# A change to a kernel

A Trainium2 kernel in raw Bass. Each change is traced through the code before it is run; then its result is given, and at the end why.

## The inputs

From the reference program:

~~~python
D_MODEL = 1024
BATCH = 1
SEQ = 256
DEPTH = 2
CHUNK = 64
N_EVEN = (DEPTH + 1) // 2
N_ODD = DEPTH // 2
EPS = 1e-6
ADA_SCALE = 0.5
MIX_WIDTH = D_MODEL
POOL_WIDTH = MIX_WIDTH // 2
POOL_WINDOWS = (2, 4, 8, 16)
N_POOL = len(POOL_WINDOWS)
POOL_GROUP = POOL_WIDTH // N_POOL
S5_WIDTH = MIX_WIDTH - POOL_WIDTH
S5_GROUP = 16
S5_GROUPS = S5_WIDTH // S5_GROUP
S5_STATE = 64
S5_DT_MIN = 1e-3
S5_DT_MAX = 1e-1
M2_INNER = 2 * D_MODEL
M2_HEADDIM = 64
M2_HEADS = M2_INNER // M2_HEADDIM
M2_GROUPS = 8
M2_HPG = M2_HEADS // M2_GROUPS
M2_STATE = 128
M2_CONV = 4
M2_BC = M2_GROUPS * M2_STATE
M2_CONV_DIM = M2_INNER + 2 * M2_BC
M2_PROJ = M2_INNER + M2_CONV_DIM + M2_HEADS
M2_DT_MIN = 1e-3
M2_DT_MAX = 1e-1
FFN_HIDDEN = 2816
N_EXPERTS = 8
TOP_K = 2
EXPERT_HIDDEN = 3584
kernel_name = "hybrid_pool_s5_ssd_moe_streaming_trunk"
~~~

The reference program's inputs, by name, type and shape:

~~~text
x: float32 [1, 256, 1024]
c: float32 [1, 1024]
ada_w: float32 [2, 1024, 6144]
ada_b: float32 [2, 6144]
norm_g: float32 [2, 4, 1024]
mix_w_in: float32 [1, 1024, 1024]
pool_w: float32 [1, 4, 128, 128]
pool_scale: float32 [1, 512]
s5_lam_re: float32 [1, 32, 64]
s5_lam_im: float32 [1, 32, 64]
s5_log_step: float32 [1, 32]
s5_b_re: float32 [1, 32, 64, 16]
s5_b_im: float32 [1, 32, 64, 16]
s5_c_re: float32 [1, 32, 16, 64]
s5_c_im: float32 [1, 32, 16, 64]
s5_d: float32 [1, 512]
s5_w_glu: float32 [1, 512, 512]
mix_w_out: float32 [1, 1024, 1024]
ffn_w_gate: float32 [1, 1024, 2816]
ffn_w_up: float32 [1, 1024, 2816]
ffn_w_down: float32 [1, 2816, 1024]
m2_w_in: float32 [1, 1024, 6176]
m2_conv_w: float32 [1, 4, 4096]
m2_conv_b: float32 [1, 4096]
m2_dt_bias: float32 [1, 32]
m2_a_log: float32 [1, 32]
m2_d: float32 [1, 32]
m2_norm_g: float32 [1, 2048]
m2_w_out: float32 [1, 2048, 1024]
moe_w_router: float32 [1, 1024, 8]
moe_b_router: float32 [1, 8]
moe_w_gate: float32 [1, 8, 1024, 3584]
moe_w_up: float32 [1, 8, 1024, 3584]
moe_w_down: float32 [1, 8, 3584, 1024]
~~~

## The kernel

This version passes the check below. Parts that the changes do not touch are left out, as marked.

~~~python
from contextlib import ExitStack
import concourse.bass as bass
from concourse import mybir
ALU = mybir.AluOpType
ACT = mybir.ActivationFunctionType
AX = mybir.AxisListType
F32 = mybir.dt.float32
I32 = mybir.dt.int32
P = 128
D = 1024
KC = D // P
TOK = 256
NB = TOK // P
EPS = 1e-6
HALF = 512
NADA = 6 * D // HALF
POOL_WINDOWS = (2, 4, 8, 16)
NQ = 16
# ... lines 19 to 26 left out
TILE = 4096
S5_SLOTS = 4
L1_SLOTS = 6
ROUND = 12582912.0
TWO_PI = 6.283185
# ... lines 32 to 38 stand in the diff
        tiles.append((kind, n, slot))
    head = [("ada0", n) for n in range(4)] + [("mixin", 1), ("mixin", 0)]
    head += [("ada0", n) for n in range(4, NADA)] + [("glu", 0), ("mixout", 0), ("mixout", 1)]
    for n, (kind, i) in enumerate(head):
        put(kind, i, n % S5_SLOTS)
# ... lines 44 to 52 left out
    for n, (kind, i) in enumerate(ffn):
        put(kind, i, (n + 4) % RING)
    l1 = [("xbc", n) for n in range(8)] + [("z", n) for n in range(4)] + [("m2out", n) for n in range(4)]
    for n, (kind, i) in enumerate(l1):
# ... lines 57 to 60 left out
AT = {(kind, n): i for i, (kind, n, _) in enumerate(TILES)}
# ... lines 62 to 65 left out
LAST_SLOT6 = max(i for i, t in enumerate(TILES) if t[2] == 6)
# ... lines 67 to 69 left out
for _i, (_k, _n, _s) in enumerate(TILES):
# ... lines 71 to 89 left out
def hybrid_trunk(nc, a, out):
    with ExitStack() as ctx:
# ... lines 92 to 95 left out
        ps = [ctx.enter_context(nc.psum_tensor(f"bank{i}", [P, HALF], F32)) for i in range(8)]
        ring = sb("ring", [P, RING, TILE])
        x = sb("x", [P, NB, D])
        ident = sb("ident", [P, P])
        tri_after = sb("tri_after", [P, 2, P])
        tri, after = tri_after[:, 0], tri_after[:, 1]
        ones = sb("ones", [P, P])
        slot_iota = sb("slot_iota", [P, P])
        earlier = sb("earlier", [P, NE, NE])
        cols = sb("cols", [P, 3, P])
        mod = sb("mod", [P, 2, 6, KC])
        mod_flat = mod[:, :, :, :].rearrange("p l v k -> p (l v k)")
# ... lines 108 to 125 left out
        def area(at, *shape):
            n = 1
            for s in shape:
                n *= s
            assert at + n <= ARENA, (at, n)
            v = arena[:, at:at + n]
            if len(shape) == 1:
                return v
            names = "abcd"[:len(shape)]
            return v.rearrange(f"p ({' '.join(names)}) -> p {' '.join(names)}",
                               **{k: s for k, s in zip(names, shape)})
        def slot(s, *shape):
            n = 1
            for k in shape:
                n *= k
            names = "abcd"[:len(shape)]
            return ring[:, s, 0:n].rearrange(f"p ({' '.join(names)}) -> p {' '.join(names)}",
                                             **{k: v for k, v in zip(names, shape)})
# ... lines 144 to 153 left out
        def bank(i, *shape):
            n = 1
            for k in shape:
                n *= k
            names = "abcd"[:len(shape)]
            return ps[i][:, 0:n].rearrange(f"p ({' '.join(names)}) -> p {' '.join(names)}",
                                           **{k: v for k, v in zip(names, shape)})
        lam_re, lam_im = cols[:, 0, 96:112], cols[:, 0, 112:128]
        C_PSCALE, C_S5D, C_M2G, C_CONVB, C_C = 64, 68, 72, 88, 120
        def norm_col(layer, i):
# ... lines 164 to 177 stand in the diff
        ys = area(12288, 4, TOK)
        b_raw, bb = area(10240, 2, NQ, 16), area(10752, 2, NQ, 16)
        c_raw = area(12288, 2, 4, P)
        grow = area(13312, D)
        modparts = area(13312, HALF), area(18944, HALF)
# ... lines 183 to 195 stand in the diff
        STEP, LRSTEP, MAG, LR, TAU, PA, FR, FI, PB, PC, INV, SIN1 = range(12)
        prm = hd[:, 0:3].rearrange("p a b c -> p (a b c)").rearrange("p (r q) -> p r q", q=NQ)
        log_step = prm[:, FR:FI + 1].rearrange("p a q -> p (a q)")
        act_f = area(2048, 2, 4, TOK)
# ... lines 200 to 202 left out
        bc = slot(6, 2, NG, TOK)
# ... lines 204 to 222 left out
        slots_flat = cols[:, 2, 0:(2 * NE + 1) * NB * 3]
        slots_of = cols[:, 2, 0:2 * NE * NB * 3].rearrange("p (q e b i) -> p q e b i", q=2, e=NE, b=NB)
        slots = cols[:, 2, 102:108].rearrange("p (b i) -> p b i", b=NB)
# ... lines 226 to 241 left out
        names = """small_in x_dec_in step_dec_in s5_in c_in pw_dec_in l1_in consts t_iota rows_turned cols_ready cT_zero c_ready
            ada_copied ada_turned ada_summed mod_ready inv_ready band_ready
            step_exp step_ready mag_ready inv_tail turn_ready turn_sin tab_ready tab_sin bx_zero bx_ready b_turned bt_ready c_turned ct_zero ct_ready
            xn_ready turned hT_low hT_high gs_ready u_mm u_ready pool_mm pool_in_ready pool_out_mm pool_out
            bu_mm z_ready neg_ready q_ready y_mm yskip ys_ready glu_mm glu_sig yT_ready gg_ready grow_mm grow_ready
# ... lines 247 to 261 left out
            def inc(self, ins, name):
                ins.then_inc(s[name], 1)
                self.n[name] = self.n.get(name, 0) + 1
# ... lines 265 to 312 left out
        def _(sp):
            def part(w, n, total):
# ... lines 315 to 318 left out
            sources = {
                "ada0": lambda n: part(a["ada_w"][0], n, 6 * D), "ada1": lambda n: part(a["ada_w"][1], n, 6 * D),
                "mixin": lambda n: part(a["mix_w_in"][0], n, D), "mixout": lambda n: part(a["mix_w_out"][0], n, D),
                "glu": lambda n: (w_cols(a["s5_w_glu"][0], 0, HALF), 4, HALF),
                "gate": lambda n: part(a["ffn_w_gate"][0], n, FFN), "up": lambda n: part(a["ffn_w_up"][0], n, FFN),
# ... lines 324 to 330 left out
            def small(dst, src):
                sp.dma_start(dst, src).then_inc(s["small_in"], 16)
# ... lines 333 to 342 left out
            for i, (kind, n, sl) in enumerate(TILES):
                src, k, w = sources[kind](n)
                if LAST_USER[i] is not None:
                    sp.wait_ge(s["tile_used"], LAST_USER[i] + 1)
                elif sl == 3:
                    sp.wait_ge(s["rows_turned"], 1)
                elif sl in (4, 5):
# ... lines 350 to 356 stand in the diff
                        for h in range(2):
                            sp.dma_start(c_raw[:, j, :, 64 * h:64 * h + 64],
                                         a[c_name][0].rearrange("(m g) h n -> (g h) m n", m=4)).then_inc(s["c_in"], 16)
                    sp.dma_start(pw, a["pool_w"][0].rearrange("g p n -> p g n")).then_inc(s["pw_dec_in"], 16)
                if (kind, n) == ("ada0", NADA - 1):
                    sp.dma_start(dtw[:, :, :], w_cols(a["m2_w_in"][0], INNER + 4096, HEADS)).then_inc(s["l1_in"], 16)
                    sp.dma_start(rw[:, :, :], w_cols(a["moe_w_router"][0], 0, NE)).then_inc(s["l1_in"], 16)
                    at = 0
                    for b_name, wide in (("m2_dt_bias", HEADS), ("m2_a_log", HEADS), ("m2_d", HEADS), ("moe_b_router", NE)):
                        sp.dma_start(bro[:, at:at + wide], a[b_name].broadcast_to([P, wide])).then_inc(s["l1_in"], 16)
# ... lines 367 to 371 left out
            def load_expert(one, ready, place):
                for what, t, m in ORDER:
                    for h in range(m):
# ... lines 375 to 377 left out
                        if what == "d":
                            dst = piece(at, 1, 2 * D) if m == 4 else piece(at, 2, D)
                            src = wd_pairs[one, :, t * 4 + h:t * 4 + h + 1, :] if m == 4 \
                                else wd[one, :, t * 8 + 2 * h:t * 8 + 2 * h + 2, :]
                        elif m == 4:
                            dst = piece(at, 2, D)
                            src = (wg if what == "g" else wu)[one, :, 2 * h:2 * h + 2, t * D:(t + 1) * D]
                        else:
                            dst = piece(at, 4, HALF)
                            src = (wg if what == "g" else wu)[one, :, 4 * h:4 * h + 4, t * D:t * D + HALF]
                        sp.dma_start(dst, src.rearrange("e p k n -> p (e k) n")).then_inc(piece_full[at], 16)
            def first_pass_ready(n):
                if n < PIECES0:
                    sp.wait_ge(s["tile_used"], MOE0 + n // 2 - RING + 1)
                elif n < PIECES:
                    sp.wait_ge(s["x_ready"], 6)
                else:
                    sp.wait_ge(s["tile_used"], MOE0 + n - PIECES + 1)
            for e in range(NE):
                load_expert(slice(e, e + 1), lambda j: first_pass_ready(e * ITEM + j),
                            lambda j: (e * ITEM + j) % PIECES)
            sp.wait_ge(s["cnt_ready"], 1)
            with sp.register("sp_items") as items:
                sp.reg_mov(items, NE)
                over = sp.value_load(cnt[0:1, 16:17])
                with sp.If(over > 0):
                    sp.wait_ge(s["tile_used"], MOE0 + NE * ITEM)
                    with sp.Fori(0, NE) as e:
                        n = sp.value_load(cnt[0:1, bass.ds(e + NE, 1)])
                        with sp.If(n > 0):
                            k = sp.snap(items)
                            load_expert(bass.ds(e, 1),
                                        lambda j: sp.wait_ge(s["tile_used"], k * ITEM + (MOE0 + j - PIECES0 + 1)),
                                        lambda j: j % PIECES0)
                            sp.reg_add(items, items, 1)
            for b in range(NB):
                sp.wait_ge(s["final"], b + 1)
                sp.dma_start(out[0, b * P:(b + 1) * P, :], x[:, b, :]).then_inc(s["stored"], 16)
            sp.wait_ge(s["stored"], 16 * NB)
        @block.gpsimd
        def _(pool):
            c = Counted(pool)
            g = nc.gpsimd
            for dst, v, op, pattern, cm in (
                    (ident[:, :], 0.0, ALU.not_equal, [[-1, P]], 1), (tri[:, :], 1.0, ALU.is_ge, [[1, P]], -1),
                    (after[:, :], 1.0, ALU.is_gt, [[-1, P]], 1),
                    (earlier[:, :, :], 1.0, ALU.is_gt, [[1, NE], [-1, NE]], 0)):
                c.then(g.memset(dst, v), "consts")
                c.inc(g.affine_select(out=dst, in_=dst, compare_op=op, fill=1.0 if op == ALU.not_equal else 0.0,
# ... lines 427 to 433 left out
            for i, win in enumerate(POOL_WINDOWS):
                c.inc(g.memset(inv_cnt[:, i, 16:TOK], 1.0 / win), "inv_tail")
            c.inc(g.memset(ct, 0.0), "ct_zero")
            c.inc(g.memset(bx, 0.0), "bx_zero")
            for i, win in enumerate(POOL_WINDOWS):
                b = band[:, i]
# ... lines 440 to 447 left out
            for b in range(NB):
                v = band[:, :, b, b * P:(b + 1) * P]
                c.then(g.tensor_tensor(v, v, ident[:, :].unsqueeze(1).broadcast_to([P, 4, P]), ALU.subtract), "band_ready")
            pool.wait_ge(s["tab_sin"], 2)
            for q in range(NQ):
# ... lines 453 to 464 stand in the diff
            pool.wait_ge(s["l1_in"], 96)
            for n in range(NB * NG):
                blk, grp = n // NG, n % NG
                if n >= 2:
                    pool.wait_ge(s["y_ready"], n - 1)
                src = xs[:, blk, TOK * grp:TOK * grp + TOK].rearrange("p (j c) -> p j c", j=4)
                for dst, v in ((xdt, hd[:, DT, blk, 4 * grp:4 * grp + 4]),
                               (xd, bro[:, 2 * HEADS + 4 * grp:2 * HEADS + 4 * grp + 4])):
                    c.inc(g.tensor_tensor(dst[:, n % 2].rearrange("p (j c) -> p j c", j=4), src,
# ... lines 474 to 489 left out
        def _(act):
            c = Counted(act)
            f = nc.scalar.activation
            def load(dst, src, name):
                act.dma_start(dst, src).then_inc(s[name], 16)
            load(x[:, :, :], a["x"][0].rearrange("(b p) d -> p b d", p=P), "x_dec_in")
            load(log_step, a["s5_log_step"].broadcast_to([P, 2 * NQ]), "step_dec_in")
            for i, n in enumerate(("s5_b_re", "s5_b_im")):
                load(b_raw[:, i], a[n][0].rearrange("(q g) n h -> (g n) q h", g=2), "s5_in")
            def ada(i):
# ... lines 500 to 502 left out
                c.inc(f(modparts[i // NADA], ps[6][:, :], ACT.Copy), "ada_copied")
# ... lines 504 to 509 left out
            def y_squares(n, base=0, prescale=None):
                f(sqrt_table[:, n - 1:n], eps[:, 0:1], ACT.Sqrt)
                for k, i in enumerate(OUT_ORDER[n - 1]):
# ... lines 513 to 521 left out
            def hT_high(n, n_mod, shift, dst=hT):
                act.wait_ge(s["turned"], n)
                act.wait_ge(s["gs_ready"], n)
                act.wait_ge(s["mod_ready"], n_mod)
                for kc in range(KC // 2, KC):
                    c.inc(f(dst[:, kc], bank(kc // 2, 2, TOK)[:, kc % 2], ACT.Identity, bias=shift[:, kc:kc + 1],
                            scale=gs[:, kc:kc + 1]), "hT_high")
            def grow_rows(n, dst, base=4):
                act.wait_ge(s["grow_mm"], n)
                for h in range(2):
                    c.inc(f(dst[:, HALF * h:HALF * h + HALF], ps[base + h][:, :], ACT.Copy), "grow_ready")
# ... lines 533 to 536 left out
            c.inc(f(cT[:, :, 0], cols[:, 1, C_C:C_C + KC], ACT.Silu), "c_ready")
            act.wait_ge(s["step_dec_in"], 16)
            for h in range(2):
                rows_h = slice(64 * h, 64 * h + 64)
                c.inc(f(prm[rows_h, STEP], log_step[rows_h, h:2 * NQ:2], ACT.Exp), "step_exp")
            act.wait_ge(s["step_ready"], 1)
            c.inc(f(prm[:, MAG], prm[:, LRSTEP], ACT.Exp), "mag_ready")
            ada(0)
            act.wait_ge(s["turn_ready"], 1)
            for row in (SIN1, PB):
# ... lines 547 to 560 stand in the diff
                qs = slice(half * NQ // 2, (half + 1) * NQ // 2)
                for k in range(2):
                    if k:
                        c.inc(f(tables[:, 1, qs], tables[:, 1, qs], ACT.Sin, bias=quarter_turn[:, 0:1], scale=-TWO_PI), "tab_sin")
                    else:
                        c.inc(f(tables[:, 0, qs], tables[:, 0, qs], ACT.Sin, scale=TWO_PI), "tab_sin")
# ... lines 567 to 574 stand in the diff
            act.wait_ge(s["ct_zero"], 1)
            for h in range(2):
                for j in range(4):
# ... lines 578 to 584 stand in the diff
                act.wait_ge(s["pool_mm"], i + 1)
                c.inc(f(pool_in[:, i % 2], ps[i % 2][:, 0:TOK], ACT.Copy), "pool_in_ready")
            def pool_scaled(i):
                act.wait_ge(s["pool_out_mm"], i + 1)
                c.inc(f(yT[:, i], ps[i % 2][:, TOK:HALF], ACT.Copy,
                        scale=cols[:, 1, C_PSCALE + i:C_PSCALE + i + 1]), "pool_out")
            def gelu(m):
                act.wait_ge(s["yskip"], m + 1)
                c.inc(f(ys[:, m], ys[:, m], ACT.Gelu_apprx_tanh), "ys_ready")
            def negate(q):
                act.wait_ge(s["z_ready"], 2 * q + 1)
                if q >= 2:
                    act.wait_ge(s["q_ready"], 2 * (q - 1))
                c.inc(f(zz[q % 2][:, 2], zz[q % 2][:, 0], ACT.Copy, scale=-1.0), "neg_ready")
# ... lines 599 to 612 stand in the diff
                    gelu((q - 6) // 4)
            negate(NQ - 1)
            gelu(3)
            for m in range(4):
                act.wait_ge(s["glu_mm"], m + 1)
                c.inc(f(uT[:, m], ps[m][:, 0:TOK], ACT.Sigmoid), "glu_sig")
            act.wait_ge(s["ada_turned"], NADA)
            grow_rows(1, grow)
            act.wait_ge(s["q_ready"], 2 * NQ)
# ... lines 622 to 626 left out
            hT_high(2, 2, mod[:, 0, 3])
# ... lines 628 to 639 left out
            hT_high(3, 3, mod[:, 1, 0])
# ... lines 641 to 645 left out
            def xs_copy(m):
                act.wait_ge(s["xs_turned"], 2 * m + 2)
                c.inc(f(xs[:, :, 2 * P * m:2 * P * (m + 1)], bank(4 + m % 2, NB, 2 * P), ACT.Copy), "xs_ready")
# ... lines 649 to 654 left out
            for n in range(32):
                act.wait_ge(s["conv_done"], n + 1)
                if n < 16:
                    if n >= 2:
                        act.wait_ge(s["xs_turned"], n - 1)
                    dst = xsT[:, n % 2]
                else:
                    if n == 16:
                        act.wait_ge(s["tile_used"], LAST_SLOT6 + 1)
                    dst = bc[:, n // 8 - 2, n % 8]
                c.inc(f(dst, conv[:, n % 2], ACT.Silu), "silu_done")
                if n == 4:
                    act.wait_ge(s["cs_mm"], 1)
                    act.wait_ge(s["ada_turned"], turn_of(2 * NADA - 1) + 1)
                    c.then(f(csrow, ps[6][0:NB * HEADS, 2 * P:3 * P], ACT.Copy), "act_step")
# ... lines 670 to 673 left out
                if n in (21, 25):
                    h = (n - 21) // 4
                    act.wait_ge(s["b_turned1"], 4 * h + 4)
                    c.inc(f(btok[:, 4 * h:4 * h + 4], bank(4 + h, 4, P), ACT.Copy), "btok_ready")
# ... lines 678 to 744 left out
        def _(dve):
            c = Counted(dve)
            v = nc.vector
            tt, ts, stt = v.tensor_tensor, v.tensor_scalar, v.scalar_tensor_tensor
# ... lines 749 to 774 left out
            def scale_cols(n, n_mod, scale, g):
                dve.wait_ge(s["mod_ready"], n_mod)
                if n > 1:
                    dve.wait_ge(s["hT_high"], 4 * (n - 1))
                c.then(stt(gs[:, :], scale, 1.0, g, ALU.add, ALU.mult), "gs_ready")
            def hT_low(n, shift, dst=hT):
                dve.wait_ge(s["turned"], n)
                for kc in range(KC // 2):
                    c.inc(ts(dst[:, kc], bank(kc // 2, 2, TOK)[:, kc % 2], gs[:, kc:kc + 1], shift[:, kc:kc + 1],
                             ALU.mult, ALU.add), "hT_low")
            def gate_cols(n, gate, g):
                dve.wait_ge(s["mod_ready"], c.n["mod_ready"])
# ... lines 787 to 789 left out
            def residual(n, n_sq, n_root, rows_, base=0, prescaled=False):
                def finish(b):
                    col = slice(2 + b, 3 + b)
# ... lines 793 to 797 left out
                    c.inc(stt(x[:, b], tmp[:, b], rst[:, col], x[:, b], ALU.mult, ALU.add), "x_ready")
                dve.wait_ge(s["grow_ready"], 2 * n)
                for k, i in enumerate(OUT_ORDER[n - 1]):
# ... lines 801 to 805 left out
                    at = slice(HALF * (i % 2), HALF * (i % 2) + HALF)
# ... lines 807 to 818 left out
            c.then(v.tensor_copy(cols[:, :, :], bank(0, 3, P)), "cols_ready")
            c.then(ts(prm[:, LR], lam_re, -1e-4, None, ALU.min), step)
            dve.wait_ge(s["t_iota"], 1)
            for i, win in enumerate(POOL_WINDOWS):
# ... lines 823 to 834 left out
            c.inc(stt(prm[:, PB], prm[:, TAU], 0.25, prm[:, PB], ALU.add, ALU.subtract), "turn_ready")
# ... lines 836 to 844 left out
            for dst, p1, p2, op in ((FR, PA, PB, ALU.add), (FI, PB, PA, ALU.subtract)):
                c.then(tt(prm[:, dst], prm[:, p1], prm[:, LR], ALU.mult), step)
                c.then(tt(prm[:, PC], prm[:, p2], lam_im, ALU.mult), step)
                c.then(tt(prm[:, dst], prm[:, dst], prm[:, PC], op), step)
                c.then(tt(prm[:, dst], prm[:, dst], prm[:, INV], ALU.mult), step)
            dve.wait_ge(s["s5_in"], 32)
            fr = prm[:, FR].unsqueeze(2).broadcast_to([P, NQ, 16])
            fi = prm[:, FI].unsqueeze(2).broadcast_to([P, NQ, 16])
            for dst, other, op in ((0, 1, ALU.subtract), (1, 0, ALU.add)):
                c.then(tt(bb[:, dst], b_raw[:, dst], fr, ALU.mult), step)
                c.then(tt(bb_tmp, b_raw[:, other], fi, ALU.mult), step)
                c.then(tt(bb[:, dst], bb[:, dst], bb_tmp, op), step)
            dve.wait_ge(s["bx_zero"], 1)
# ... lines 858 to 864 stand in the diff
                tS, tC = tables[:, 0, qs], tables[:, 1, qs]
                for q in range(quarter * NQ // 4, (quarter + 1) * NQ // 4):
                    c.inc(ts(tables[:, 0, q], t_row, prm[:, TAU, q:q + 1], None, ALU.mult), step)
                dve.wait_ge(s[step], c.n[step])
                c.then(ts(tC, tS, ROUND, -ROUND, ALU.add, ALU.add), step)
                c.then(tt(tS, tS, tC, ALU.subtract), step)
                c.inc(stt(tC, tS, -1.0, tS, ALU.mult, ALU.max), "tab_ready" if quarter % 2 else step)
            table_turns(0)
            mods(0, 4)
            scale_cols(1, 1, mod[:, 0, 1], norm_col(0, 0))
            hT_low(1, mod[:, 0, 0])
            table_turns(1)
# ... lines 877 to 893 stand in the diff
                c.then(tt(bu[:, 1], t[:, 0], bu[:, 1], ALU.subtract), step)
                if q >= 2:
                    dve.wait_ge(s["q_ready"], 2 * (q - 1))
                for k in range(2):
                    c.inc(v.tensor_tensor_scan(zz[q % 2][:, k], prm[:, MAG, q:q + 1].broadcast_to([P, TOK]), bu[:, k],
                                               0.0, ALU.mult, ALU.add), "z_ready")
                if q in (6, 10, 14):
                    skip((q - 6) // 4)
                dve.wait_ge(s["z_ready"], 2 * (q + 1))
            skip(3)
            mods(4, NADA)
            gate_cols(1, mod[:, 0, 2], norm_col(0, 1))
            gate_cols(2, mod[:, 0, 5], norm_col(0, 3))
            for m in range(4):
                dve.wait_ge(s["glu_sig"], m + 1)
                c.inc(tt(yT[:, 4 + m], ys[:, m], uT[:, m], ALU.mult), "yT_ready")
            residual(1, 6, 1, grow)
            norm_x(2)
            scale_cols(2, 2, mod[:, 0, 4], norm_col(0, 2))
            hT_low(2, mod[:, 0, 3])
# ... lines 914 to 925 left out
            gate_cols(3, mod[:, 1, 2], norm_col(1, 1))
            residual(2, 12, 3, grow)
            norm_x(3)
            scale_cols(3, 3, mod[:, 1, 1], norm_col(1, 0))
            hT_low(3, mod[:, 1, 0])
# ... lines 931 to 934 left out
            c.then(tt(hd[:, DA], bank(6, NB, HEADS), dt_bias, ALU.add), step)
            c.inc(stt(hd[:, TMP0], hd[:, DA], -1.0, hd[:, DA], ALU.mult, ALU.min), "dt_pre")
# ... lines 937 to 941 left out
            c.then(stt(hd[:, DA], hd[:, DT], -1.0, hd[:, TMP1, 0:1].broadcast_to([P, NB, HEADS]), ALU.mult, ALU.mult),
                   "da_ready")
            for n in range(32):
# ... lines 945 to 948 left out
                def tap(k):
                    return cols[:, 2, 32 * k + n:32 * k + n + 1]
                c.then(ts(y, p[:, 0:TOK], tap(3), cols[:, 1, C_CONVB + n:C_CONVB + n + 1], ALU.mult, ALU.add), step)
                for k in (2, 1):
                    c.then(stt(y[:, 3 - k:TOK], p[:, 0:TOK - 3 + k], tap(k), y[:, 3 - k:TOK], ALU.mult, ALU.add), step)
                c.inc(stt(y[:, 3:TOK], p[:, 0:TOK - 3], tap(0), y[:, 3:TOK], ALU.mult, ALU.add), "conv_done")
            scale_cols(4, MODS1, mod[:, 1, 4], norm_col(1, 2))
            dve.wait_ge(s["consts"], 2)
            c.inc(v.tensor_reduce(pick[:, :], ident.rearrange("p (j r) -> p r j", j=4)[:, 0:NE, :], AX.X, ALU.add), "rwg_ready")
# ... lines 958 to 1146 left out
            for b in range(NB):
                c.inc(stt(x[:, b], tmp2[:, b], rst[:, 2 + b:3 + b], x[:, b], ALU.mult, ALU.add), "final")
        @block.tensor
        def _(pe):
            mm, turn = nc.tensor.matmul, nc.tensor.transpose
# ... lines 1152 to 1154 left out
            def chain(out_, pairs, **kw):
                for i, (l, r) in enumerate(pairs):
                    ins = mm(out_, l, r, start=i == 0, stop=i == len(pairs) - 1, **kw)
                return ins
            def stay_warm(n, bk):
                for _ in range(n):
                    mm(ps[bk][:, 0:P], ident[:, :], ident[:, :], start=True, stop=True)
            def first_chain(out_, pairs, n):
                for i, kc in enumerate((0, 4, 1, 5, 2, 6, 3, 7)):
                    pe.wait_ge(s["hT_high" if kc >= 4 else "hT_low"], 4 * (n - 1) + kc % 4 + 1)
                    l, r = pairs[kc]
                    ins = mm(out_, l, r, start=i == 0, stop=i == KC - 1)
                return ins
            def ada_mm(i):
                if i:
                    pe.wait_ge(s["ada_copied"], turn_of(i))
                w = slot(arrived(ADA[i]), KC, HALF)
                for half in range(2):
                    for j in range(4):
                        kc = 2 * j + half
                        ins = mm(ps[6][32 * j:32 * j + 32, :], cT[:, kc, :], w[:, kc, :], start=half == 0, stop=half == 1)
                ins.then_inc(s["tile_used"], 1)
            def ada_turn(i):
                pe.wait_ge(s["ada_copied"], turn_of(i) + 1)
                if i in (NADA, 2 * NADA - 2):
                    pe.wait_ge(s["mod_ready"], 2 if i == NADA else 3)
                for k in range(4):
                    at = 4 * i + k
                    ins = mm(ps[7][:, at:at + 1], modparts[i // NADA][:, P * k:P * k + P], ones[:, 0:1], start=True, stop=True)
                ins.then_inc(s["ada_turned"], 1)
            def turn_x(n):
                for b in range(NB):
                    pe.wait_ge(s["xn_ready"], 2 * (n - 1) + b + 1)
                    for kc in range(KC):
                        ins = turn(ps[kc // 2][:, TOK * (kc % 2) + P * b:TOK * (kc % 2) + P * b + P],
                                   (xn if n > 1 else xn0)[:, b, P * kc:P * kc + P], ident[:, :])
                ins.then_inc(s["turned"], 1)
            def row_products(col, base):
                for kc in range(KC):
                    ins = mm(ps[base + kc // 4][:, P * (kc % 4):P * (kc % 4) + P], col[:, kc:kc + 1].broadcast_to([P, P]),
                             ident[:, :], start=True, stop=True)
# ... lines 1196 to 1199 left out
            for i in range(3):
                ins = turn(ps[0][:, P * i:P * i + P], rows[:, i, :], ident[:, :])
            ins.then_inc(s["rows_turned"], 1)
            stay_warm(WARM_C, 5)
# ... lines 1204 to 1217 stand in the diff
                ada_turn(i)
                if i == 0:
                    pe.wait_ge(s["cols_ready"], 1)
                    turn_x(1)
# ... lines 1222 to 1241 stand in the diff
            for i in range(2):
                for m in range(4):
                    ins = turn(ps[i][:, P * m:P * m + P], c_raw[:, i, m], ident[:, :])
            ins.then_inc(s["c_turned"], 1)
            pe.wait_ge(s["u_ready"], 2)
            def mixin_pool(b):
                w = slot(arrived(AT["mixin", 0]), KC, HALF)
                if b == 0:
                    pe.wait_ge(s["ct_ready"], 16)
                chain(ps[b][:, :], [(hT[:, kc, P * b:P * b + P], w[:, kc]) for kc in range(KC)]).then_inc(s["u_mm"], 1)
                if b:
                    pe.wait_ge(s["u_mm"], 4)
                    pe.sem_inc(s["tile_used"], 1)
            def pool_windows(i):
                if i == 0:
                    pe.wait_ge(s["u_ready"], 4)
                    pe.wait_ge(s["band_ready"], 6)
                    pe.wait_ge(s["pw_dec_in"], 16)
                if i >= 2:
                    pe.wait_ge(s["pool_out"], i - 1)
                chain(ps[i % 2][:, 0:TOK], [(u_tok[:, b, P * i:P * i + P], band[:, i, b]) for b in range(NB)])\
                    .then_inc(s["pool_mm"], 1)
# ... lines 1264 to 1306 stand in the diff
            w = slot(arrived(AT["glu", 0]), 4, HALF)
            for m in range(4):
                chain(ps[m][:, 0:TOK], [(w[:, k, P * m:P * m + P], ys[:, k]) for k in range(4)]).then_inc(s["glu_mm"], 1)
            pe.wait_ge(s["gg_ready"], 1)
# ... lines 1311 to 1315 left out
            for h in range(2):
                i = AT["mixout", h]
                w = slot(arrived(i), KC, HALF)
                if h == 0:
                    pe.sem_inc(s["tile_used"], 1)
                for b in range(NB):
                    chain(ps[2 * b + h][:, :], [(yT[:, kc, P * b:P * b + P], w[:, kc]) for kc in range(KC)])\
# ... lines 1323 to 1334 left out
            def ada_columns(n):
                pe.wait_ge(s["ada_summed"], n - 1)
                for k in range(4):
                    at = 4 * (NADA + n) + k
                    ins = mm(ps[7][:, at:at + 1], modsum[:, n % 2, P * k:P * k + P], ones[:, 0:1], start=True, stop=True)
                ins.then_inc(s["tile_used"], 1)
            def ffn_down(t):
                n = 2 if t == 5 else 4
                w = slot(arrived(AT["down", t]), n, D)
                pe.wait_ge(s["f_act"], 4 * t + n)
                for i in range(4):
                    b, h = i // 2, i % 2
                    for j in range(n):
                        ins = mm(ps[i][:, :], act_f[:, t % 2, j, P * b:P * b + P], w[:, j, HALF * h:HALF * h + HALF],
# ... lines 1349 to 1356 left out
            for t in range(6):
                n_f = 2 if t == 5 else 4
                g, u = AT["gate", t], AT["up", t]
                wg = slot(arrived(g), KC, P * n_f)
                wu = slot(arrived(u), KC, P * n_f)
                for j in range(n_f):
                    n = 4 * t + j
                    for k, w in enumerate((wg, wu)):
                        if n:
                            pe.wait_ge(s["f_act" if k else "f_silu"], n)
                        pairs = [(w[:, kc, P * j:P * j + P], hT[:, kc]) for kc in range(KC)]
                        ins = chain(ps[4 + k][:, 0:TOK], pairs) if n or k else first_chain(ps[4][:, 0:TOK], pairs, 2)
# ... lines 1369 to 1437 left out
            pe.wait_ge(s["mod_ready"], MODS1)
# ... lines 1439 to 1535 left out
            for i, kc in enumerate((0, 4, 1, 5, 2, 6, 3, 7)):
                j = i % 4
                pe.wait_ge(s["hT_high" if kc >= 4 else "hT_low"], 12 + kc % 4 + 1)
# ... lines 1539 to 1548 left out
            chain(ps[1][:, 2 * NE:3 * NE], [(ones[:, :], sel[:, 0]), (ones[:, :], sel[:, 1])]).then_inc(s["pos_mm"], 1)
# ... lines 1550 to 1569 left out
            def expert(first_pass, g, k, nb, m, added, after_gate, after_turns):
# ... lines 1571 to 1594 left out
                def turn_hidden(t):
# ... lines 1596 to 1599 left out
                    for b, w in enumerate(bank_columns(nb, m, WIDTHS[t])):
                        for i in range(w // P):
                            if t < 3:
                                at = 2 * P * (i // 2) + i % 2
                                part = sg[:, b, at:at + 2 * P - 1:2]
                            else:
                                part = sg[:, b, P * i:P * i + P]
# ... lines 1607 to 1719 left out
~~~

## The check

Each version is built for the chip and then run in the instruction-level simulator with its race detector on. The run must end, and the outputs must be finite and agree with the reference within bounds. A version can fail by a data race, a semaphore race, a deadlock, NaN or inf, wrong values, a read of memory that it has not written, or a refusal by the build. The simulator fills memory that was never written with NaN and refuses most reads of bytes that still belong to an earlier tile.

## Change 1, to the kernel above

~~~diff
--- before.py
+++ after.py
@@ -32,7 +32,7 @@
 INV_TWO_PI = 0.15915494309189535
 WIDTHS = (512, 512, 512, 256)
 ITEM = 42
-ADA_AT = {4: 4, 5: 5, 7: 6, 8: 7, 10: 8, 11: 9, 13: 10, 14: 11}
+ADA_AT = {4: 4, 6: 5, 8: 6, 9: 7, 11: 8, 12: 9, 14: 10, 15: 11}
 def plan():
     tiles = []
     def put(kind, n, slot):
@@ -164,14 +164,14 @@
             at = (layer * 4 + i) * KC
             return cols[:, 1, at:at + KC]
         tables = ring[:, 4:6, :].rearrange("p k (q t) -> p k q t", q=NQ)
-        bt = slot(6, NQ, 2, P)
+        bt = slot(6, 4, 2, P)
         rows = slot(3, 3, P)
         t_row = s5_tmp[:, :]
         inv_cnt = area(11264, 4, TOK)
         xn0 = area(0, NB, D)
         hT = area(0, KC, TOK)
         yT = area(0, KC, TOK)
-        ct = area(2048, NQ, 2, P)
+        ct = area(2048, NQ, 2, 32)
         band = area(8192, 4, NB, TOK)
         u_tok = area(10240, NB, HALF)
         uT = area(11264, 4, TOK)
@@ -183,13 +183,14 @@
         modsum = area(8192, 2, HALF)
         temps = area(14336, 2, 2, TOK)
         zz = area(7424, 3, TOK), area(16384, 3, TOK)
-        qq = area(17408, 2, 2, 2, TOK)
+        qq = tuple(area(at, 2, 2, TOK) for at in (17408, 18432, 3072, 4096))
+        STEP_BANKS = (2, 3, 5)
         xn = area(14336, NB, D)
         junk_sq = area(16384, 4, HALF)
         sqrt_table = sb("sqrt_table", [P, 4])
         OUT_ORDER = ((0, 2, 1, 3), (0, 1, 2, 3), (0, 1, 2, 3))
         tmp = area(14336, NB, D)
-        bx = area(14336, 2, NQ, P)
+        bx = area(14336, 2, 4, P)
         pw = area(6144, 4, P)
         pool_in = area(6656, 2, TOK)
         bb_tmp = area(7168, NQ, 16)
@@ -350,7 +351,7 @@
                     sp.wait_ge(s["q_ready"], 2 * NQ)
                     sp.wait_ge(s["z_ready"], 2 * NQ)
                 elif sl == 6:
-                    sp.wait_ge(s["bu_mm"], NQ)
+                    sp.wait_ge(s["bu_mm"], NQ // 2)
                 sp.dma_start(slot(sl, k, w), src).then_inc(ring_full[sl], 16)
                 if (kind, n) == ("mixin", 0):
                     for j, c_name in enumerate(("s5_c_re", "s5_c_im")):
@@ -453,12 +454,12 @@
                 if q == NQ // 2:
                     pool.wait_ge(s["tab_sin"], 4)
                 pool.wait_ge(s["z_ready"], 2 * (q + 1))
-                if q >= 2:
-                    pool.wait_ge(s["y_mm"], q - 1)
+                if q >= 4:
+                    pool.wait_ge(s["y_mm"], q // 2 - 1)
                 for k in range(2):
                     if k:
                         pool.wait_ge(s["neg_ready"], q + 1)
-                    c.inc(g.tensor_tensor(qq[:, q % 2, k], zz[q % 2][:, k:k + 2],
+                    c.inc(g.tensor_tensor(qq[q % 4][:, k], zz[q % 2][:, k:k + 2],
                                           tables[:, 1 - k, q:q + 1, :].broadcast_to([P, 2, TOK]), ALU.mult), "q_ready")
             pool.wait_ge(s["xs_ready"], 8)
             pool.wait_ge(s["da_ready"], 1)
@@ -547,14 +548,12 @@
                 c.inc(f(prm[:, row], prm[:, row], ACT.Sin, scale=TWO_PI), "turn_sin")
             def bt_copy(i):
                 act.wait_ge(s["b_turned"], i + 1)
-                c.inc(f(bt[:, 2 * i:2 * i + 2], bank((4 if i < 2 else 6) + i % 2, 2, 2, P), ACT.Copy), "bt_ready")
+                c.inc(f(bt[:, 2 * i:2 * i + 2], bank(6 + i, 2, 2, P), ACT.Copy), "bt_ready")
             ada(1)
             ada(2)
             ada(3)
+            hT_high(1, 1, mod[:, 0, 0])
             for i in range(2):
-                bt_copy(i)
-            hT_high(1, 1, mod[:, 0, 0])
-            for i in range(2, 4):
                 bt_copy(i)
             def table_sines(half):
                 act.wait_ge(s["tab_ready"], half + 1)
@@ -567,8 +566,6 @@
             table_sines(0)
             act.wait_ge(s["band_ready"], 6)
             for h in range(2):
-                for i in range(4 + 2 * h, 6 + 2 * h):
-                    bt_copy(i)
                 act.wait_ge(s["u_mm"], h + 1)
                 c.inc(f(uT[:, 2 * h:2 * h + 2], bank(4 + h, 2, TOK), ACT.Copy), "u_ready")
             act.wait_ge(s["c_turned"], 1)
@@ -578,7 +575,7 @@
                     at = 32 * j + 16 * h
                     for i in range(2):
                         src = bank(i, 4, P)[64 * h:64 * h + 64, :, at:at + 16]
-                        dst = ct[64 * h:64 * h + 64, j:NQ:4, i, at:at + 16]
+                        dst = ct[64 * h:64 * h + 64, j:NQ:4, i, 16 * h:16 * h + 16]
                         c.inc(f(dst, src, ACT.Copy), "ct_ready")
             table_sines(1)
             def pool_to_sbuf(i):
@@ -599,14 +596,14 @@
             for q in range(NQ):
                 if q:
                     negate(q - 1)
-                if q < 2:
-                    act.wait_ge(s["u_mm"], 3 + q)
+                if q in (0, 3):
+                    act.wait_ge(s["u_mm"], 3 + q // 3)
                     act.wait_ge(s["bx_ready"], 8)
-                    c.inc(f(u_tok[:, q], ps[q][:, :], ACT.Copy), "u_ready")
+                    c.inc(f(u_tok[:, q // 3], ps[q // 3][:, :], ACT.Copy), "u_ready")
+                if 5 <= q < 9:
+                    pool_scaled(q - 5)
                 if 4 <= q < 8:
-                    pool_scaled(q - 4)
-                if 3 <= q < 7:
-                    pool_to_sbuf(q - 3)
+                    pool_to_sbuf(q - 4)
                 if q in ADA_AT:
                     ada(ADA_AT[q])
                 if q in (6, 10, 14):
@@ -858,7 +855,7 @@
             for h in range(2):
                 for j in range(4):
                     at = 32 * j + 16 * h
-                    c.inc(v.tensor_copy(bx[64 * h:64 * h + 64, :, j:NQ:4, at:at + 16],
+                    c.inc(v.tensor_copy(bx[64 * h:64 * h + 64, :, :, at:at + 16],
                                         bb[64 * h:64 * h + 64, :, j:NQ:4, :]), "bx_ready")
             def table_turns(quarter):
                 qs = slice(quarter * NQ // 4, (quarter + 1) * NQ // 4)
@@ -877,17 +874,17 @@
             table_turns(2)
             table_turns(3)
             def skip(m):
-                dve.wait_ge(s["y_mm"], 4 * m + 4)
-                c.inc(stt(ys[:, m], uT[:, m], cols[:, 1, C_S5D + m:C_S5D + m + 1], ps[4 + m % 2][:, 0:TOK],
+                dve.wait_ge(s["y_mm"], 2 * m + 2)
+                c.inc(stt(ys[:, m], uT[:, m], cols[:, 1, C_S5D + m:C_S5D + m + 1], bank(4, 2, TOK)[:, m % 2],
                           ALU.mult, ALU.add), "yskip")
             dve.wait_ge(s["u_ready"], 2)
-            dve.wait_ge(s["b_turned"], 8)
+            dve.wait_ge(s["b_turned"], 2)
             dve.wait_ge(s["tab_sin"], 2)
             for q in range(NQ):
-                t, bu = temps[:, q % 2], bank(2 + q % 2, 2, TOK)
+                t, bu = temps[:, q % 2], bank(STEP_BANKS[q % 3], 2, TOK)
                 if q == NQ // 2:
                     dve.wait_ge(s["tab_sin"], 4)
-                dve.wait_ge(s["bu_mm"], q + 1)
+                dve.wait_ge(s["bu_mm"], q // 2 + 1)
                 c.then(tt(t, bu, tables[:, 0, q:q + 1, :].broadcast_to([P, 2, TOK]), ALU.mult), step)
                 c.then(tt(bu, bu, tables[:, 1, q:q + 1, :].broadcast_to([P, 2, TOK]), ALU.mult), step)
                 c.inc(tt(bu[:, 0], bu[:, 0], t[:, 1], ALU.add), step)
@@ -1204,14 +1201,10 @@
             pe.wait_ge(s["c_ready"], 1)
             pe.wait_ge(s["consts"], 9)
             def b_turn(i):
-                if i == 0:
-                    pe.wait_ge(s["bx_ready"], 8)
-                if i == 2:
-                    pe.wait_ge(s["mod_ready"], 1)
-                if i >= 4:
-                    pe.wait_ge(s["bt_ready"], i - 1)
+                pe.wait_ge(s["bx_ready"], 8)
+                pe.wait_ge(s["mod_ready"], 1)
                 for k in range(4):
-                    ins = turn(ps[(4 if i < 2 else 6) + i % 2][:, P * k:P * k + P], bx[:, k % 2, 2 * i + k // 2], ident[:, :])
+                    ins = turn(ps[6 + i][:, P * k:P * k + P], bx[:, k % 2, 2 * i + k // 2], ident[:, :])
                 ins.then_inc(s["b_turned"], 1)
             for i in range(3):
                 ada_mm(i)
@@ -1222,20 +1215,16 @@
                 if i == 1:
                     stay_warm(WARM_ADA, 5)
             ada_mm(3)
-            b_turn(0)
-            b_turn(1)
             ada_turn(3)
             w = slot(arrived(AT["mixin", 1]), KC, HALF)
-            pe.wait_ge(s["bt_ready"], 2)
             for m in range(4):
                 pairs = [(w[:, kc, P * m:P * m + P], hT[:, kc]) for kc in range(KC)]
                 dst = ps[4 + m // 2][:, TOK * (m % 2):TOK * (m % 2) + TOK]
                 ins = chain(dst, pairs) if m else first_chain(dst, pairs, 1)
                 if m % 2:
                     ins.then_inc(s["u_mm"], 1)
-                if m < 3:
-                    b_turn(2 * m + 2)
-                    b_turn(2 * m + 3)
+                if m < 2:
+                    b_turn(m)
             pe.wait_ge(s["u_mm"], 2)
             pe.sem_inc(s["tile_used"], 1)
             pe.wait_ge(s["c_in"], 64)
@@ -1264,43 +1253,50 @@
             def pool_products(i):
                 pe.wait_ge(s["pool_in_ready"], i + 1)
                 chain(ps[i % 2][:, TOK:HALF], [(pw[:, i], pool_in[:, i % 2])]).then_inc(s["pool_out_mm"], 1)
-            def s5_out(q):
-                pe.wait_ge(s["q_ready"], 2 * (q + 1))
-                m = q // 4
-                if q % 4 == 0 and m >= 2:
+            def s5_out(p):
+                pe.wait_ge(s["q_ready"], 4 * (p + 1))
+                m = p // 2
+                if p % 2 == 0 and m >= 2:
                     pe.wait_ge(s["yskip"], m - 1)
-                z = qq[:, q % 2]
                 for i in range(2):
-                    for k, part in enumerate((z[:, 0, i], z[:, 1, i])):
-                        ins = mm(ps[4 + m % 2][:, 0:TOK], ct[:, q, i], part, start=q % 4 == 0 and i == 0 and k == 0,
-                                 stop=q % 4 == 3 and i == 1 and k == 1)
+                    for k in range(2):
+                        for q in (2 * p, 2 * p + 1):
+                            at = 32 * (q % 4)
+                            ins = mm(bank(4, 2, TOK)[at:at + 32, m % 2], ct[:, q, i], qq[q % 4][:, k, i],
+                                     start=i == 0 and k == 0, stop=i == 1 and k == 1)
                 ins.then_inc(s["y_mm"], 1)
-            def s5_in(q):
-                if q >= 2:
-                    pe.wait_ge(s["z_ready"], 2 * (q - 1))
-                if q >= 4:
-                    pe.wait_ge(s["bt_ready"], q // 2 + 1)
+            def s5_in(p):
+                if p:
+                    pe.wait_ge(s["z_ready"], 2 * (2 * p - 1))
+                if p % 4 == 0:
+                    pe.wait_ge(s["bt_ready"], p // 4 + 1)
                 for k in range(2):
-                    ins = mm(ps[2 + q % 2][:, TOK * k:TOK * k + TOK], bt[:, q, k], uT[:, q // 4], start=True, stop=True)
+                    for q in (2 * p, 2 * p + 1):
+                        at = slice(32 * (q % 4), 32 * (q % 4) + 32)
+                        ins = mm(bank(STEP_BANKS[q % 3], 2, TOK)[:, k], bt[at, q // 4, k], uT[at, q // 4],
+                                 start=True, stop=True)
                 ins.then_inc(s["bu_mm"], 1)
-            s5_in(0)
-            for q in range(NQ):
-                if q + 1 < NQ:
-                    s5_in(q + 1)
+            def beside(q):
                 if q - 1 in ADA_AT:
                     ada_turn(ADA_AT[q - 1])
-                if q >= 2:
-                    s5_out(q - 2)
                 if q < 2:
                     mixin_pool(q)
+                if 5 <= q < 9:
+                    pool_products(q - 5)
                 if 4 <= q < 8:
-                    pool_products(q - 4)
-                if 3 <= q < 7:
-                    pool_windows(q - 3)
+                    pool_windows(q - 4)
                 if q in ADA_AT:
                     ada_mm(ADA_AT[q])
-            s5_out(NQ - 2)
-            s5_out(NQ - 1)
+            s5_in(0)
+            for p in range(NQ // 2):
+                beside(2 * p)
+                if p + 1 < NQ // 2:
+                    s5_in(p + 1)
+                if p:
+                    s5_out(p - 1)
+                beside(2 * p + 1)
+            s5_out(NQ // 2 - 1)
+            beside(NQ)
             pe.wait_ge(s["ys_ready"], 4)
             pe.wait_ge(s["pool_out"], 4)
             pe.wait_ge(s["z_ready"], 2 * NQ)
~~~

### Trace

1. The hunks, in order.
- `ADA_AT`: the loop trips carrying ada tiles 4 to 11 move, now ending at 15.
- Views: `bt` is slot 6 [4,2,128]; `ct` shrinks to [16,2,32]; `qq` becomes four areas; `STEP_BANKS` is (2, 3, 5); `bx` shrinks to [2,4,128].
- SP: the slot 6 wait becomes `bu_mm` 8.
- Pool: waits `y_mm` q//2-1 from q=4 and writes `qq[q % 4]`.
- ACT: two `bt_copy` calls, from banks 6 and 7; `ct` columns repacked; pool copies one trip later; the second `u_tok` copy at q=3.
- DVE: `bx` fill repacked; `skip` waits `y_mm` 2m+2 and reads bank 4, half m%2; step banks q%3; `bu_mm` q//2+1.
- PE: two `b_turn`s; `s5_out` and `s5_in` work on pairs with 32-wide column and row tiles; `beside` holds the side work.

2. Do the packed weights keep their meaning? For q=4m+j, `bx[64h.., :, m, 32j+16h..]` receives `bb[.., 4m+j]`, with both sides [64,2,4,16]. Pool still zeroes `bx`. `b_turn(i)` turns m=2i and 2i+1, so `bt[32j:32j+32, m, k]` holds state q in 32 rows, with zeros in the off blocks. The matching rhs is `uT[32j:32j+32, m]`. `ct[:, q, i]` is [128,32], and its output goes to partitions 32j..32j+31. The values agree, and the starts 0, 32, 64 and 96 are the tile positions TensorE has.

3. Do the arena areas overlap? `ct` takes 2048 to 3072; `qq` takes 17408, 18432, 3072 and 4096, each of 1024. `hT` ends at 2048 and `pw` starts at 6144. `temps` covers the new `bx` (14336 to 15360), and DVE waits `b_turned` 2 before using it. The second `modparts` at 18944 lies in `qq[1]`, but only ada tiles from 12 on use it. The old `qq` covered those same words. No overlap is live.

4. `s5_in`, by hand. p=0: q=0 to bank 2, q=1 to bank 3. p=1: q=2 to bank 5, q=3 to bank 2, after `z_ready` 2, so q=0 is finished with bank 2. p=2: q=4 to bank 3, q=5 to bank 5, after `z_ready` 6, so q=1 and q=2 are done. p=7: q=14 to bank 5, q=15 to bank 2, after `z_ready` 26; the earlier users are 11 and 12. Two row tiles in flight always have different banks, since 2p and 2p+1 differ modulo 3. Bank 5 held u columns, and PE waits `u_ready` 2 first.

5. Is `qq` reused too soon? Pool q=4 waits `y_mm` 1, which ends `s5_out(0)` (q=0,1). q=6 waits 2; q=15 waits 6, covering q=11. `zz` still waits for `q_ready`. This closes.

6. Could the order hang? `s5_in(p+1)` needs scans of q=2p, which need `bu_mm` p+1 and `q_ready` for 2p-2. Pool at 2p-2 needs `y_mm` p-2, already issued. DVE `skip(0)` at q=6 needs `y_mm` 2 from `s5_out(1)`, issued after `s5_in(3)`, which needs `z_ready` 10 (q=4). At q=14, `skip(2)` needs `y_mm` 6 from `s5_out(5)`, behind `s5_in(7)`, which needs 26 (q=12). ACT at q=4 copies window 0, issued in `beside(4)`; `pool_products(0)` is in `beside(5)`, and `pool_products(3)` in `beside(8)` follows ACT q=7. The last `ada_turn`, for tile 11, is in `beside(16)`. No cycle appears.

7. Banks 6 and 7: `b_turn` waits `mod_ready` 1. `ada_mm(4)` in `beside(4)` comes after PE waited `bt_ready` 1 in `s5_in(0)`, so bank 6 is free. `ada_turn(4)` waits `ada_copied` 5, an ACT instruction behind both `bt_copy` calls in a strict FIFO. This closes.

8. Do the start flags in bank 4 destroy sums? Each q starts its own quadrant at i=0, k=0 and ends it within the call. The flag clears bits over bank × quadrant but not data, and half 0's groups are complete before half 1's start in any quadrant. The sums survive.

9. Who reads bank 4 while PE writes it? The earlier kernel gave `skip` `ps[4 + m % 2]`, so consecutive m used banks 4 and 5. Now both halves are in bank 4, while the guard is still `if p % 2 == 0 and m >= 2: pe.wait_ge(s["yskip"], m - 1)`. Take m=1, p=2: `s5_out(2)` waits only `q_ready` 12, with no `yskip`. It writes bank 4, partitions 0 to 63, columns 256 to 511. `skip(0)` on DVE waits `y_mm` 2 and reads bank 4, all partitions, columns 0 to 255.

10. Does another wait order them? PE reaches `s5_out(2)` at p=3 after `s5_in(4)`, which waits `z_ready` 14, the q=6 scans. DVE issues `skip(0)` right behind those scans. So the PE wait ends just before `skip(0)` starts, and `q_ready` 12 comes from Pool's q=5 products, whose scans are earlier on DVE. The reverse order is not forced either: `skip(0)` needs `y_mm` 2, not 3. ACT's gelu follows `yskip`, but PE waits nothing from it here. The pair is unordered and close in time.

11. The same holds later: `s5_out(4)` (m=2) waits `yskip` 1 while `skip(1)` may be reading the other half; `s5_out(6)` waits 2 with `skip(2)` still open. The Trainium skill's PSUM page says a TensorE write and a VectorE read in one bank × quadrant collide even at disjoint columns, and the chip does not arbitrate. The guard is one output block too old for a shared bank.

12. Weighing: layout, arena, step banks and semaphore counts hold, and no wait is met by foreign increments. The fault met first is the bank 4 conflict between `s5_out(2)` and `skip(0)`, which no wait orders. A race detector checking PSUM by bank should report it; only one checking by bytes would let it through. The forecast is a PSUM bank conflict.

Verdict before the run: it fails with a data race (chance of passing: 14 in 100).

### Result

The version failed with a data race.

~~~text
PsumBankConflict: PSUM bank conflict (core 0): PE WRITE(bank4) and the earlier DVE READ(bank4) both use PSUM bank 4, partitions 0-31, and nothing orders them: the earlier instruction is DVE instruction #128 and engine PE is only synchronized with DVE instructions through #127.
Prior Instruction I-3139 : DVE TensorScalarPtr wait:S[y_mm]>=2 out=[dt.float32@arena_set+12288:[[19456, 128], [1, 256]]] in=[dt.float32@arena_set+11264:[[19456, 128], [1, 256]], dt.float32@cols_set+196:[[384, 128], [1, 1]], dt.float32@bank4_set:[[512, 128], [1, 256]]] op0=AluOpType.mult reverse0=False op1=AluOpType.add reverse1=False apply_transpose=False is_tensor_scalar_addr=False is_scalar_tensor_tensor=True is_tensor_tensor_scan=False negate_second_output=False  update:S[yskip]++1
Current Instruction I-6037 :  PE Matmult wait:S[q_ready]>=12 out=[dt.float32@bank4_set+256:[[512, 32], [1, 256]]] in=[dt.float32@arena_set+17408:[[19456, 128], [1, 256]], dt.float32@arena_set+2304:[[19456, 128], [1, 32]]] start_tensor_calc=True stop_tensor_calc=False tile_size=(128, 32) tile_position=(0, 0) 
~~~

## Trying a fix

Step 9 found it: DVE #128, `skip(0)` with `y_mm>=2`, reads bank 4, while `s5_out(2)` with `q_ready>=12` writes `bank4_set+256`. Block m must wait for `yskip` m, not m-1; this guard also mends `s5_out(4)` and `s5_out(6)`.

~~~diff
--- before.py
+++ after.py
@@ -1257,6 +1257,6 @@
                 pe.wait_ge(s["q_ready"], 4 * (p + 1))
                 m = p // 2
-                if p % 2 == 0 and m >= 2:
-                    pe.wait_ge(s["yskip"], m - 1)
+                if p % 2 == 0 and m:
+                    pe.wait_ge(s["yskip"], m)
                 for i in range(2):
                     for k in range(2):
~~~

Each new block now starts only after DVE has read the previous one, so `skip(0)` to `skip(2)` are ordered before `s5_out(2)`, `s5_out(4)` and `s5_out(6)`. The new risk is a cycle, but the skips need `y_mm` 2, 4 and 6 and scans through q=6, 10 and 14, all supplied by pairs that PE issues earlier. A hidden fault in the row tiles or the left-out lines remains possible; a pass is more likely. Chance of passing: 82 in 100.

The patched version passed the check.

The run confirms that with `yskip` m before each block m ≥ 1, the check reports no conflict in bank 4; the patched version was not run on a chip. The patch cures the fault and keeps both halves in bank 4 and every other part of the change. It gives up the overlap of `skip(m - 1)` with the first matmuls of block m.

## Why change 1 failed

Two engines that use one PSUM bank in the same 32-partition quadrant need an order between them, even at disjoint columns. That rule stands in the message and in the Trainium skill's PSUM page.

Before the change `ps[4 + m % 2]` gave neighbouring blocks different banks, so the latest DVE reader of a block's bank was `skip(m - 2)`, which `yskip` m-1 covered.

A chip can be harmed: that page reports `PSUM_COLLISION` and mostly wrong reads when such a write and read overlap in time. `skip(0)` comes right after the q=6 scans, and PE has only the `bt_ready` 2 wait and the four matmuls of `s5_in(4)` and the `q_ready` wait between those scans and `s5_out(2)`, so an overlap is possible; not run on a chip.

The trace in hindsight. Steps 9 and 10 decided it: they named `s5_out(2)` against `skip(0)`, and the message shows that pair. It does not print the `z_ready` 14 of step 10, which agrees with its #127.

Step 11's later pairs, `s5_out(4)` with `skip(1)` and `s5_out(6)` with `skip(2)`, recount as equally unordered; the failing run stopped before them.

The result settles the doubt in step 12: for two engines in PSUM, the detector works by bank and partitions, not bytes. Step 7 rests on `turn_of`, whose lines are left out. Step 1 is wrong in one detail, which does not touch the fault: ada tile 4 stays on trip 4, and only tiles 5 to 11 move.

To carry over. When outputs that alternated between two PSUM banks are packed as halves of one bank, recheck the write guard for each block: it must cover the latest reader of the other half on another engine in the same quadrants, since disjoint columns do not separate two engines.
